# A change to a kernel

A Trainium2 kernel in Tile. Each change is traced through the code before it is run; then its result is given, and at the end why.

## The inputs

From the reference program:

~~~python
D_MODEL = 1024
BATCH = 1
SEQ = 256
DEPTH = 2
N_MIXERS = 3
D_HEAD = 64
ROT_DIM = D_HEAD // 4
ROPE_THETA = 500000.0
D_FF = 2816
PLE_DIM = 256
RMS_EPS = 1e-6
NEG_INF = -1e30
N_NORMS = 8
A_PAIRS = ((128, 1), (512, 4), (2048, 16))
A_HEADS = 8
A_BLOCK = 64
B_HEADS = 16
B_KV_HEADS = 4
B_RADIUS = 128
B_BLOCK = 128
C_HEADS = 16
GRID_W = 64
NA_ROWS = 8
NA_COLS = 16
NA_QC = 16
NA_KC = 2 * NA_QC
kernel_name = "hybrid_dilated_swa_natten_macaron"
_drawn_inputs = setup_inputs
def setup_inputs(seed: int = 0) -> dict:
    key = jax.random.key(seed)
    ks = jax.random.split(key, 16)
    f32 = jnp.float32
    def dense(k, shape, fan_in):
        return jax.random.normal(k, shape, f32) * (fan_in ** -0.5)
    n_a = len(range(0, DEPTH, N_MIXERS))
    n_b = len(range(1, DEPTH, N_MIXERS))
    n_c = len(range(2, DEPTH, N_MIXERS))
    ng = len(A_PAIRS)
    return {
        "x": jax.random.normal(ks[0], (BATCH, SEQ, D_MODEL), f32),
        "p": jax.random.normal(ks[1], (DEPTH, BATCH, SEQ, PLE_DIM), f32),
        "norm_g": 1.0 + 0.02 * jax.random.normal(ks[2], (DEPTH, N_NORMS, D_MODEL), f32),
        "ffn_wi": dense(ks[3], (DEPTH, 2, D_MODEL, 2 * D_FF), D_MODEL),
        "ffn_wo": dense(ks[4], (DEPTH, 2, D_FF, D_MODEL), D_FF),
        "ple_proj": dense(ks[5], (DEPTH, PLE_DIM, D_MODEL), PLE_DIM),
        "ple_gate": dense(ks[6], (DEPTH, D_MODEL, D_MODEL), D_MODEL),
        "a_wqkv": dense(ks[7], (n_a, D_MODEL, 3 * ng * A_HEADS * D_HEAD), D_MODEL),
        "a_wo": dense(ks[8], (n_a, A_HEADS * D_HEAD, D_MODEL), A_HEADS * D_HEAD),
        "b_wqkv": dense(ks[9], (n_b, D_MODEL, (B_HEADS + 2 * B_KV_HEADS) * D_HEAD), D_MODEL),
        "b_wo": dense(ks[10], (n_b, B_HEADS * D_HEAD, D_MODEL), B_HEADS * D_HEAD),
        "b_sink": 0.5 * jax.random.normal(ks[11], (n_b, B_HEADS), f32),
        "c_wqkv": dense(ks[12], (n_c, D_MODEL, 3 * C_HEADS * D_HEAD), D_MODEL),
        "c_wo": dense(ks[13], (n_c, C_HEADS * D_HEAD, D_MODEL), C_HEADS * D_HEAD),
        "c_rpb": 0.1 * jax.random.normal(ks[14], (n_c, C_HEADS, 2 * NA_ROWS - 1, 2 * NA_COLS - 1), f32),
    }
def setup_inputs(seed=0):
    import zlib
    import numpy as np
    out = dict(_drawn_inputs(seed))
    spreads = {}
    factors = {'b_sink': 8.0}
    for name, (base, spread) in spreads.items():
        noise = np.random.default_rng([zlib.crc32(name.encode()), seed]).standard_normal(out[name].shape)
        drawn = base * np.exp(spread * noise) if base else spread * noise
        out[name] = __import__('jax').numpy.asarray(drawn.astype(out[name].dtype))
    for name, factor in factors.items():
        out[name] = (out[name] * factor).astype(out[name].dtype)
    return out
~~~

## The kernel

This version passes the check below.

~~~python
from contextlib import ExitStack
import concourse.bass as bass
import concourse.tile as tile
from concourse import mybir
from concourse.masks import make_identity
from concourse._compat import with_exitstack
F32 = mybir.dt.float32
F32R = mybir.dt.float32r
I32 = mybir.dt.int32
AF = mybir.ActivationFunctionType
ALU = mybir.AluOpType
P = 128
D = 1024
KT = D // P
DFF = 2816
NJ = DFF // 256
DH = 64
EPS = 1e-6
PASSES = ((0, 0), (0, 1), (1, 0))
@with_exitstack
def trunk_kernel(ctx, tc, x, p, norm_g, ffn_wi, ffn_wo, ple_proj, ple_gate, a_wqkv, a_wo,
                 b_wqkv, b_wo, b_sink, rope, mask_a, mask_b, out):
    nc = tc.nc
    pool = lambda name, bufs, **kw: ctx.enter_context(tc.tile_pool(name=name, bufs=bufs, **kw))
    const = pool("const", 1)
    stat = pool("stat", 8)
    raws = pool("raws", 4)
    wts = pool("wts", 9)
    hgs = pool("hgs", 1)
    m4 = pool("m4", 11)
    w2 = pool("w2", 12)
    ps_y = pool("ps_y", 4, space=bass.MemoryType.PSUM)
    ps_a = pool("ps_a", 2, space=bass.MemoryType.PSUM)
    ps_t = pool("ps_t", 2, space=bass.MemoryType.PSUM)
    ident = const.tile([P, P], F32, name="ident")
    make_identity(nc, ident)
    h = [const.tile([P, D], F32, name=f"h{t}") for t in range(2)]
    def small():
        return stat.tile([P, 1], F32, name="small", tag="small", bufs=40)
    def w2_tile(shape, dt=F32):
        return w2.tile(shape, dt, name="w2t", tag="w2t")
    def m4_tile(shape, dt=F32):
        return m4.tile(shape, dt, name="m4t", tag="m4t")
    def bank(which, shape=(P, 512)):
        pl = {"y": ps_y, "a": ps_a, "t": ps_t}[which]
        return pl.tile(list(shape), F32, name=f"ps{which}", tag=f"ps{which}")
    def split(dst_hi, dst_lo, src):
        nc.scalar.copy(dst_hi, src)
        nc.vector.tensor_tensor(dst_lo, src, dst_hi.bitcast(F32), ALU.subtract)
    def weight(loads, later=False):
        raw = raws.tile([P, 1024], F32, name="raw", tag="raw")
        w = wts.tile([P, 2, 1024], F32R, name="w", tag="w")
        for dst, src in loads:
            nc.sync.dma_start(dst(raw), src)
        def halves():
            for i in range(0, 1024, 512):
                split(w[:, 0, i:i + 512], w[:, 1, i:i + 512], raw[:, i:i + 512])
            return w
        if later:
            return halves
        split(w[:, 0, :], w[:, 1, :], raw)
        return w
    def weight_kt2(src, c, cols, later=False):
        n = len(cols)
        wd = 512 // n
        v = src[c * 256:(c + 1) * 256, :].rearrange("(kt p) f -> p kt f", p=P)
        return weight([
            (lambda r, i=i: r.rearrange("p (kt f) -> p kt f", kt=2)[:, :, i * wd:(i + 1) * wd],
             v[:, :, c0:c0 + wd]) for i, c0 in enumerate(cols)], later)
    def weight_rows(src, k):
        return weight([(lambda r: r, src[k * P:(k + 1) * P, :])])
    def inv_rms(parts, factor):
        k = 256.0 / (3.0 * factor)
        accs = []
        for a in parts:
            junk = w2_tile([P, 512])
            s = small()
            nc.scalar.activation(junk, a, AF.Square, scale=k / 32.0, accum_out=s)
            accs.append(s)
        v, z0, t0, z1, t1, q, r = [small() for _ in range(7)]
        stt = nc.vector.scalar_tensor_tensor
        nc.vector.tensor_scalar(v, accs[0], accs[1], EPS * k * k, ALU.add, ALU.add)
        nc.vector.tensor_scalar(z0.bitcast(I32), v.bitcast(I32), -0.5, 1597463007.0 - 2.0 ** 31, ALU.mult, ALU.add)
        stt(t0, z0, z0, v, ALU.mult, ALU.mult)
        stt(z1, t0, -3.0, z0, ALU.add, ALU.mult)
        stt(t1, z1, z1, v, ALU.mult, ALU.mult)
        stt(q, t1, -40.0 / 3.0, t1, ALU.add, ALU.mult)
        stt(r, q, 80.0, z1, ALU.add, ALU.mult)
        return r
    def load_g(row):
        gb = const.tile([P, D], F32, name="gb", tag="gb", bufs=2)
        nc.sync.dma_start(gb, norm_g[row // 8, row % 8:row % 8 + 1, :].partition_broadcast(P))
        return gb
    class Act:
        def __init__(self, t, row):
            self.t, self.row, self.T = t, row, None
        def fin(self):
            if self.T is not None:
                return
            t = self.t
            self.T = hgs.tile([P, 2, D], F32R, name=f"hgT{t}", tag=f"hgT{t}")
            for q in range(2):
                pt = bank("t")
                for k in range(4):
                    kk = 4 * q + k
                    nc.tensor.transpose(pt[:, k * P:(k + 1) * P], h[t][:, kk * P:(kk + 1) * P], ident)
                hg = w2_tile([P, 4, P])
                nc.vector.tensor_tensor(hg, pt.rearrange("p (k q) -> p k q", k=4),
                                        gcol[:, 4 * q:4 * q + 4, self.row].unsqueeze(2).broadcast_to([P, 4, P]), ALU.mult)
                qs = slice(q * 512, (q + 1) * 512)
                split(self.T[:, 0, qs], self.T[:, 1, qs], hg.rearrange("p k q -> p (k q)"))
            self.rstd = inv_rms([h[t][:, 0:512], h[t][:, 512:1024]], 1.0)
    def boundary(t, y, gb, factor, row):
        yg = []
        for i in range(2):
            g = w2_tile([P, 512])
            nc.vector.tensor_tensor(g, y[i], gb[:, i * 512:(i + 1) * 512], ALU.mult)
            yg.append(g)
        r = inv_rms(y, factor)
        for i in range(2):
            s = slice(i * 512, (i + 1) * 512)
            nc.vector.scalar_tensor_tensor(h[t][:, s], yg[i], r, h[t][:, s], ALU.mult, ALU.add)
        if row is not None:
            return Act(t, row)
    def lhs(a, hl, k):
        return a.T[:, hl, k * P:(k + 1) * P]
    def nothing():
        pass
    def proj(ps, a, ws, mid=nothing, part=range(4)):
        a.fin()
        for c in part:
            for k in range(2):
                for n, (xh, wh) in enumerate(PASSES):
                    nc.tensor.matmul(ps, lhs(a, xh, 2 * c + k), ws[c][:, wh, k * 512:(k + 1) * 512],
                                     start=(c == 0 and k == 0 and n == 0), stop=(c == 3 and k == 1 and n == 2))
            if c == 1:
                mid()
    def rowprods(y, lhsf, ws, first=True, last=True, tail=2, after=None):
        n = len(ws)
        tail = min(tail, n) if last else 0
        def one(k, half):
            for i, (xh, wh) in enumerate(PASSES):
                nc.tensor.matmul(y[half], lhsf(k, xh), ws[k][:, wh, half * 512:(half + 1) * 512],
                                 start=(first and k == 0 and i == 0), stop=(last and k == n - 1 and i == 2))
        for k in range(n - tail):
            for half in range(2):
                one(k, half)
            if after:
                after(k)
        for half in range(2):
            for k in range(n - tail, n):
                one(k, half)
    def ffn(acts, wi, wo, gb, row, nxt, first=None):
        w1, w2s, sus, uT, y, fps = {}, {}, {}, {}, {}, {}
        if first:
            w1[0] = first
        def f1(t, j, mid=nothing, part=range(4)):
            if j not in w1:
                w1[j] = [weight_kt2(wi, c, (j * 256, DFF + j * 256)) for c in range(4)]
            if 0 in part:
                fps[t] = bank("a")
            ps = fps[t]
            proj(ps, acts[t], w1[j], mid, part)
            if 3 not in part:
                return
            su = w2_tile([P, 2, 256])
            nc.scalar.activation(su[:, 0, :], ps[:, 0:256], AF.Silu, scale=acts[t].rstd)
            nc.vector.scalar_tensor_tensor(su[:, 1, :], ps[:, 256:512], acts[t].rstd, su[:, 0, :],
                                           ALU.mult, ALU.mult)
            sus[t, j] = su
        def tr(t, j):
            su = sus.pop((t, j))
            pt = bank("t")
            for f in range(2):
                nc.tensor.transpose(pt[:, f * P:(f + 1) * P], su[:, 1, f * P:(f + 1) * P], ident)
            u = w2_tile([P, 2, 256], F32R)
            split(u[:, 0, :], u[:, 1, :], pt[:, 0:256])
            uT[t, j] = u
        def f2(t, j):
            if j not in w2s:
                w2s[j] = [weight_rows(wo, 2 * j + f) for f in range(2)]
            if j == 0:
                y[t] = [bank("y") for _ in range(2)]
            u = uT.pop((t, j))
            rowprods(y[t], lambda f, hl: u[:, hl, f * P:(f + 1) * P], w2s[j], j == 0, j == NJ - 1)
        f1(0, 0)
        f1(0, 1, acts[1].fin)
        tr(0, 0)
        f1(1, 0)
        tr(0, 1)
        f2(0, 0)
        f1(1, 1)
        tr(1, 0)
        f2(1, 0)
        for j in range(2, NJ - 1):
            f1(0, j)
            tr(1, j - 1)
            f1(1, j)
            tr(0, j)
            f2(0, j - 1)
            f2(1, j - 1)
        j = NJ - 1
        f1(0, j)
        tr(1, j - 1)
        f2(0, j - 1)
        tr(0, j)
        f1(1, j, part=(0, 1))
        f2(0, j)
        a0 = boundary(0, y[0], gb, 0.5, row)
        f1(1, j, part=(2, 3))
        f2(1, j - 1)
        nxt()
        tr(1, j)
        a0.fin()
        f2(1, j)
        a1 = boundary(1, y[1], gb, 0.5, row)
        return [a0, a1]
    rp = const.tile([P, 2, 32], F32, name="rp")
    def rope_(q, t, nh):
        v = q.rearrange("p (h d) -> p h d", d=DH)
        rt = w2_tile([P, 2, 8, 16])
        cc = rp[:, t, 0:16].unsqueeze(1).broadcast_to([P, nh, 16])
        sn = rp[:, t, 16:24].unsqueeze(1).broadcast_to([P, nh, 8])
        sp = rp[:, t, 24:32].unsqueeze(1).broadcast_to([P, nh, 8])
        a, b = rt[:, 0, 0:nh, :], rt[:, 1, 0:nh, :]
        nc.vector.tensor_tensor(b[:, :, 0:8], v[:, :, 8:16], sn, ALU.mult)
        nc.vector.tensor_tensor(b[:, :, 8:16], v[:, :, 0:8], sp, ALU.mult)
        nc.vector.tensor_tensor(a, v[:, :, 0:16], cc, ALU.mult)
        nc.vector.tensor_tensor(v[:, :, 0:16], a, b, ALU.add)
    def neg_scaled(a):
        r = small()
        nc.vector.tensor_scalar(r, a.rstd, -0.125, None, ALU.mult)
        return r
    def heads_T(src, dst, t, n):
        pt = bank("t")
        for i in range(n):
            nc.tensor.transpose(pt[:, i * P:(i + 1) * P], src[:, i * P:(i + 1) * P], ident)
        nc.scalar.copy(dst, pt[:, 0:n * P].rearrange("p (n q) -> p n q", n=n))
    def pv_out(o_ps, oT, slot):
        split(oT[:, 0, slot, :], oT[:, 1, slot, :], o_ps[:, 0:P])
    def transpose_p(sm_of, kts):
        pt = bank("t")
        for i, a in enumerate(kts):
            nc.tensor.transpose(pt[:, i * P:(i + 1) * P], sm_of(a), ident)
        pT = w2_tile([P, 4, P])
        nc.scalar.copy(pT, pt.rearrange("p (n q) -> p n q", n=4))
        return pT
    def out_proj(t, oTs, ws, y):
        rowprods(y, lambda k, hl: oTs[k // 4][:, hl, k % 4, :], ws)
    def mixer_a(acts, gb, row):
        msk = const.tile([P, 2, 512], F32, name="msk", tag="msk")
        nc.sync.dma_start(msk, mask_a.rearrange("(t p) k -> p t k", p=P))
        ns = {}
        def nscale(t):
            if t not in ns:
                ns[t] = neg_scaled(acts[t])
            return ns[t]
        V = {}
        qT, kT = {}, {}
        pend = []
        def flush():
            while pend:
                pend.pop()()
        def block(kind, g):
            ws = [weight_kt2(a_wqkv[0], c, ((kind * 3 + g) * 512,)) for c in range(4)]
            if kind == 2:
                dst = V[g] = m4_tile([P, 2, 512])
            else:
                dst = (qT, kT)[kind][g] = m4_tile([P, 4, 256])
            def one(t, mid=flush):
                ps = bank("a")
                proj(ps, acts[t], ws, mid)
                if kind == 2:
                    nc.scalar.activation(dst[:, t, :], ps, AF.Copy, scale=acts[t].rstd)
                    return
                q = w2_tile([P, 512])
                nc.scalar.activation(q, ps, AF.Copy, scale=nscale(t) if kind == 0 else acts[t].rstd)
                rope_(q, t, 8)
                pend.append(lambda: heads_T(q, dst[:, :, t * P:(t + 1) * P], t, 4))
            return one
        def scores(t, hd):
            rows = slice(64 * (hd % 2), 64 * (hd % 2) + 64)
            pr = hd // 2
            s = bank("y")
            qs = slice(t * P, (t + 1) * P)
            for g, (c0, ks) in enumerate(((0, slice(0, 256)), (256, qs), (384, qs))):
                n = ks.stop - ks.start
                nc.tensor.matmul(s[:, c0:c0 + n], qT[g][rows, pr, qs], kT[g][rows, pr, ks], start=True, stop=True)
            sm = w2_tile([P, 512])
            mn, den, rd = small(), small(), small()
            nc.vector.tensor_tensor_reduce(sm, s, msk[:, t, :], 1.0, 3e38, ALU.add, ALU.min, accum_out=mn)
            nc.scalar.activation(sm, sm, AF.Exp, scale=-1.0, bias=mn, accum_out=den)
            nc.vector.reciprocal(rd, den)
            nc.vector.tensor_scalar(sm, sm, rd, None, ALU.mult)
            return sm
        oT, o_ps = {}, {}
        pTs = {}
        def trans(t, hd):
            sm = sms.pop((t, hd))
            pTs[t, hd] = transpose_p(lambda i: sm[:, i * P:(i + 1) * P], range(4))
        def values(t, hd):
            pT = pTs.pop((t, hd))
            if hd % 2 == 0:
                o_ps[t] = bank("a")
            rows = slice(64 * (hd % 2), 64 * (hd % 2) + 64)
            for i, (g, kt) in enumerate(((0, 0), (0, 1), (1, t), (2, t))):
                nc.tensor.matmul(o_ps[t][rows, 0:P], V[g][:, kt, hd * DH:(hd + 1) * DH], pT[:, i, :],
                                 start=(i == 0), stop=(i == 3))
            if hd == 0:
                oT[t] = m4_tile([P, 2, 4, P], F32R)
            if hd % 2 == 1:
                pv_out(o_ps[t], oT[t], hd // 2)
        b0 = block(2, 0)
        b0(0)
        b1 = block(2, 1)
        b1(0, acts[1].fin)
        b0(1)
        b1(1)
        for g in range(3):
            for kind in range(2):
                b = block(kind, g)
                b(0)
                b(1)
        b = block(2, 2)
        b(0)
        sms = {}
        units = [(t, hd) for t in range(2) for hd in range(8)]
        def score(n):
            if n < len(units):
                sms[units[n]] = scores(*units[n])
        b(1, lambda: [score(n) for n in range(2)])
        return attend(units, score, trans, values, 2,
                      [lambda k=k: weight_rows(a_wo[0], k) for k in range(4)],
                      lambda t: [oT[t]], gb, row)
    def attend(units, score, trans, values, done, wload, oTs, gb, row):
        ahead = 4
        for n in range(done, ahead):
            score(n)
        trans(*units[0])
        res, ws = [], []
        def finish(t):
            if not ws:
                ws.extend(f() for f in wload)
            y = [bank("y") for _ in range(2)]
            out_proj(t, oTs(t), ws, y)
            res.append(boundary(t, y, gb, 1.0, row))
        for n, u in enumerate(units):
            score(n + ahead)
            if n + 1 < len(units):
                trans(*units[n + 1])
            values(*u)
            if n == 8:
                finish(0)
        res[0].fin()
        finish(1)
        return res
    def mixer_b(acts, gb, row):
        msk = const.tile([P, 2, 512], F32, name="msk", tag="msk")
        nc.sync.dma_start(msk[:, :, 0:256], mask_b.rearrange("(t p) k -> p t k", p=P))
        nsk = const.tile([P, 16], F32, name="nsk")
        nc.sync.dma_start(nsk, b_sink[0:1, :].partition_broadcast(P))
        nc.vector.tensor_scalar(nsk, nsk, -1.0, None, ALU.mult)
        ns = {}
        def nscale(t):
            if t not in ns:
                ns[t] = neg_scaled(acts[t])
            return ns[t]
        V = m4_tile([P, 2, 256])
        kT = m4_tile([P, 2, 256])
        qT = [m4_tile([P, 4, 256]) for _ in range(2)]
        pend = []
        def flush():
            while pend:
                pend.pop()()
        def kv_block():
            ws = [weight_kt2(b_wqkv[0], c, (1024,)) for c in range(4)]
            def one(t, mid=flush):
                ps = bank("a")
                proj(ps, acts[t], ws, mid)
                k = w2_tile([P, 512])
                nc.scalar.activation(k[:, 0:256], ps[:, 0:256], AF.Copy, scale=acts[t].rstd)
                nc.scalar.activation(V[:, t, :], ps[:, 256:512], AF.Copy, scale=acts[t].rstd)
                rope_(k[:, 0:256], t, 4)
                pend.append(lambda: heads_T(k, kT[:, :, t * P:(t + 1) * P], t, 2))
            return one
        def q_block(a):
            ws = [weight_kt2(b_wqkv[0], c, (a * 512,)) for c in range(4)]
            def one(t, mid=flush):
                ps = bank("a")
                proj(ps, acts[t], ws, mid)
                q = w2_tile([P, 512])
                nc.scalar.activation(q.rearrange("p (i u d) -> p u i d", u=2, d=DH),
                                     ps.rearrange("p (u i d) -> p u i d", u=2, d=DH),
                                     AF.Copy, scale=nscale(t))
                rope_(q, t, 8)
                pend.append(lambda: heads_T(q, qT[a][:, :, t * P:(t + 1) * P], t, 4))
            return one
        def scores(t, un):
            a, ih, u = un // 4, un // 2 % 2, un % 2
            s = bank("y")
            sm = w2_tile([P, 2, 257])
            mn = stat.tile([P, 2], F32, name="pair", tag="pair", bufs=12)
            den = stat.tile([P, 2], F32, name="pair", tag="pair", bufs=12)
            rd = stat.tile([P, 2], F32, name="pair", tag="pair", bufs=12)
            rows = slice(64 * u, 64 * u + 64)
            hd0 = 8 * a + 4 * u + 2 * ih
            for i in range(2):
                nc.tensor.matmul(s[:, i * 256:(i + 1) * 256], qT[a][rows, 2 * ih + i, t * P:(t + 1) * P],
                                 kT[rows, a, :], start=True, stop=True)
            nc.vector.tensor_copy(sm[:, :, 256], nsk[:, hd0:hd0 + 2])
            for i in range(2):
                nc.vector.tensor_tensor_reduce(sm[:, i, 0:256], s[:, i * 256:(i + 1) * 256], msk[:, t, 0:256], 1.0,
                                               nsk[:, hd0 + i:hd0 + i + 1], ALU.add, ALU.min,
                                               accum_out=mn[:, i:i + 1])
                nc.scalar.activation(sm[:, i, :], sm[:, i, :], AF.Exp, scale=-1.0, bias=mn[:, i:i + 1],
                                     accum_out=den[:, i:i + 1])
            nc.vector.reciprocal(rd, den)
            for i in range(2):
                nc.vector.tensor_scalar(sm[:, i, 0:256], sm[:, i, 0:256], rd[:, i:i + 1], None, ALU.mult)
            return sm
        oT, o_ps = {}, {}
        pTs = {}
        def trans(t, un):
            sm = sms.pop((t, un))
            pTs[t, un] = transpose_p(lambda n: sm[:, n // 2, (n % 2) * P:(n % 2 + 1) * P], range(4))
        def values(t, un):
            a, ih, u = un // 4, un // 2 % 2, un % 2
            pT = pTs.pop((t, un))
            if u == 0:
                o_ps[t] = bank("a")
            kv = 2 * a + u
            for i in range(2):
                for kt in range(2):
                    nc.tensor.matmul(o_ps[t][64 * u:64 * u + 64, i * P:(i + 1) * P], V[:, kt, kv * DH:(kv + 1) * DH],
                                     pT[:, 2 * i + kt, :], start=(kt == 0), stop=(kt == 1))
            if un % 4 == 0:
                oT[t, a] = m4_tile([P, 2, 4, P], F32R)
            if u == 1:
                o = oT[t, a]
                split(o[:, 0, 2 * ih:2 * ih + 2, :].rearrange("p n q -> p (n q)"),
                      o[:, 1, 2 * ih:2 * ih + 2, :].rearrange("p n q -> p (n q)"), o_ps[t][:, 0:256])
        def wo_pair(k):
            a, i = divmod(k, 4)
            r0 = (8 * a + i) * DH
            return weight([(lambda r, u=u: r[64 * u:64 * u + 64, :], b_wo[0, r0 + 256 * u:r0 + 256 * u + 64, :])
                           for u in range(2)])
        b0 = kv_block()
        b0(0)
        b1 = q_block(0)
        b1(0, acts[1].fin)
        b0(1)
        b1(1)
        b = q_block(1)
        b(0)
        units = [(t, un) for t in range(2) for un in range(8)]
        sms = {}
        def score(n):
            if n < len(units):
                sms[units[n]] = scores(*units[n])
        b(1, lambda: [score(n) for n in range(2)])
        flush()
        return attend(units, score, trans, values, 2, [lambda k=k: wo_pair(k) for k in range(8)],
                      lambda t: [oT[t, 0], oT[t, 1]], gb, row)
    def emb_load(layer):
        pin = w2_tile([P, 2, 256])
        load_tokens([pin[:, t, :] for t in range(2)], p[layer, 0])
        def prep():
            pt = bank("t")
            for k in range(2):
                for t in range(2):
                    c0 = k * 256 + t * P
                    nc.tensor.transpose(pt[:, c0:c0 + P], pin[:, t, k * P:(k + 1) * P], ident)
            pT = m4_tile([P, 2, 512], F32R)
            split(pT[:, 0, :], pT[:, 1, :], pt)
            return pT
        return prep
    def emb(layer, pT):
        ws = [weight_rows(ple_proj[layer], k) for k in range(2)]
        e = []
        for t in range(2):
            ps = [bank("a") for _ in range(2)]
            rowprods(ps, lambda k, hl: pT[:, hl, k * 256 + t * P:k * 256 + (t + 1) * P], ws)
            et = m4_tile([P, D])
            for i in range(2):
                nc.scalar.activation(et[:, i * 512:(i + 1) * 512], ps[i], AF.Copy, scale=0.5)
            e.append(et)
        return e
    def ple(acts, e, layer, gb, row):
        ws, res = [], []
        for t in range(2):
            acts[t].fin()
            if not ws:
                ws = [weight_rows(ple_gate[layer], k) for k in range(8)]
            z = [bank("y") for _ in range(2)]
            if t == 0:
                rowprods(z, lambda k, hl: lhs(acts[0], hl, k), ws,
                         after=lambda k: acts[1].fin() if k == 5 else None)
            else:
                rowprods(z, lambda k, hl: lhs(acts[1], hl, k), ws, tail=2 if row is not None else 8,
                         after=lambda k: res[0].fin() if k == 5 and row is not None else None)
            r = small()
            nc.vector.tensor_scalar(r, acts[t].rstd, 0.5, None, ALU.mult)
            vs = []
            for i in range(2):
                s = slice(i * 512, (i + 1) * 512)
                th = w2_tile([P, 512])
                nc.scalar.activation(th, z[i], AF.Tanh, scale=r)
                nc.vector.scalar_tensor_tensor(e[t][:, s], th, 1.0, e[t][:, s], ALU.add, ALU.mult)
                vs.append(e[t][:, s])
            res.append(boundary(t, vs, gb, 1.0, row))
            if row is None:
                store_tokens(t)
        return res
    def load_tokens(dsts, src):
        v = src.rearrange("(m r) d -> r m d", r=4)
        for t in range(2):
            for s in range(2):
                nc.sync.dma_start(dsts[t][64 * s:64 * s + 64, :], v[2 * t + s])
    def store_tokens(t):
        v = out[0].rearrange("(m r) d -> r m d", r=4)
        for s in range(2):
            nc.sync.dma_start(v[2 * t + s], h[t][64 * s:64 * s + 64, :])
    v = x[0].rearrange("(m r) d -> r m d", r=4)
    for r in range(2):
        nc.sync.dma_start(h[0][64 * r:64 * r + 64, :], v[r])
    gall = m4_tile([16, D])
    nc.sync.dma_start(gall, norm_g.rearrange("l n d -> (l n) d"))
    first = [weight_kt2(ffn_wi[0, 0], c, (0, DFF), later=True) for c in range(4)]
    for r in range(2):
        nc.sync.dma_start(h[1][64 * r:64 * r + 64, :], v[2 + r])
    gcol = const.tile([P, KT, 16], F32, name="gcol")
    pt = bank("t")
    for k in range(KT):
        nc.tensor.transpose(pt[:, 16 * k:16 * k + 16], gall[:, k * P:(k + 1) * P], ident[0:16, 0:16])
    nc.vector.tensor_copy(gcol.rearrange("p k n -> p (k n)"), pt[:, 0:16 * KT])
    acts = [Act(t, 0) for t in range(2)]
    acts[0].fin()
    first = [f() for f in first]
    load_tokens([rp[:, t, :] for t in range(2)], rope)
    for layer in range(2):
        b = 8 * layer
        acts = ffn(acts, ffn_wi[layer, 0], ffn_wo[layer, 0], load_g(b + 1), b + 2, nothing, None if layer else first)
        acts = (mixer_a if layer == 0 else mixer_b)(acts, load_g(b + 3), b + 4)
        box = []
        prep = emb_load(layer)
        acts = ffn(acts, ffn_wi[layer, 1], ffn_wo[layer, 1], load_g(b + 5), b + 6,
                   lambda: box.append(emb(layer, prep())))
        acts = ple(acts, box[0], layer, load_g(b + 7), b + 8 if layer == 0 else None)
_INS = ['x', 'p', 'norm_g', 'ffn_wi', 'ffn_wo', 'ple_proj', 'ple_gate', 'a_wqkv', 'a_wo', 'b_wqkv', 'b_wo', 'b_sink']
_OUT = (1, 256, 1024)
def _tables():
    import numpy as np
    n = 256
    pos = np.arange(n, dtype=np.float32)
    inv = np.float32(500000.0) ** (-np.arange(0, 16, 2, dtype=np.float32) / np.float32(16))
    ang = pos[:, None] * inv[None, :].astype(np.float32)
    c, s = np.cos(ang).astype(np.float32), np.sin(ang).astype(np.float32)
    rope = np.concatenate([c, c, -s, s], axis=1)
    order = np.concatenate([np.arange(r, n, 4) for r in range(4)])
    rel = order[None, :] - order[:, None]
    big = np.float32(1e30)
    zero = np.float32(0.0)
    own = np.stack([np.arange(128) + 128 * (i // 128) for i in range(n)])
    orel = np.take_along_axis(rel, own, axis=1)
    ma = np.concatenate([
        np.where(np.abs(rel) <= 64, zero, big),
        np.where((orel % 4 == 0) & (np.abs(orel) <= 256), zero, big),
        np.where((orel % 16 == 0) & (np.abs(orel) <= 1024), zero, big)], axis=1).astype(np.float32)
    mb = np.where(np.abs(rel) <= 128, zero, big).astype(np.float32)
    return {"rope": rope, "mask_a": ma, "mask_b": mb}
def kernel(**inputs):
    import numpy as _np
    import concourse.bacc as _bacc
    import concourse.tile as _tile
    from concourse.bass_utils import run_bass_kernel_spmd as _run
    nc = _bacc.Bacc("TRN2", target_bir_lowering=False, num_devices=1)
    arrays, args = {}, []
    for name, a in [(n, inputs[n]) for n in _INS] + list(_tables().items()):
        a = _np.ascontiguousarray(a)
        arrays[f"in_{name}_dram"] = a
        args.append(nc.dram_tensor(f"in_{name}_dram", a.shape, mybir.dt.from_np(a.dtype), kind="ExternalInput").ap())
    args.append(nc.dram_tensor("out_dram", _OUT, F32, kind="ExternalOutput").ap())
    with _tile.TileContext(nc) as tc:
        trunk_kernel(tc, *args)
    r = _run(nc, [arrays], core_ids=[0])
    return r.results[0]["out_dram"]
~~~

## The check

Each version is built for the chip and then run in the instruction-level simulator with its race detector on. The run must end, and the outputs must be finite and agree with the reference within bounds. A version can fail by a data race, a semaphore race, a deadlock, NaN or inf, wrong values, a read of memory that it has not written, or a refusal by the build. The simulator fills memory that was never written with NaN and refuses most reads of bytes that still belong to an earlier tile. Tile gives a tile its slot at its first write; tiles of one tag take their slots in the order in which the code first writes them, while other ready work may be reordered; a deadlock over slots is found when the kernel is built. The race detector takes semaphore waits and drains, with what follows from them, as order. Queue order serves between TensorE's matmuls and transposes, except in the row-tile case below; on another engine it does not order a compute instruction's write after an earlier compute instruction's read, whatever the distance. It also counts as data races, when nothing orders them, two engines on one PSUM bank and 32-partition quadrant, reads included; two matmuls from different row tiles of one tiling mode into one bank and quadrant; and two Pool instructions in which different Q7 cores both read or both write the same 16 partitions, the cores being counted from each operand's start partition. A wait on an engine's compute instruction covers its earlier compute instructions. Most reads of SBUF or PSUM bytes last written under another tensor's name are refused, padding included.

## Change 1, to the kernel above

~~~diff
--- before.py
+++ after.py
@@ -16,6 +16,8 @@
 NJ = DFF // 256
 DH = 64
 EPS = 1e-6
+LO = 512
+WARM = 9
 PASSES = ((0, 0), (0, 1), (1, 0))
 @with_exitstack
 def trunk_kernel(ctx, tc, x, p, norm_g, ffn_wi, ffn_wo, ple_proj, ple_gate, a_wqkv, a_wo,
@@ -58,7 +60,9 @@
             return w
         if later:
             return halves
-        split(w[:, 0, :], w[:, 1, :], raw)
+        nc.scalar.copy(w[:, 0, :], raw)
+        for i in range(0, 1024, LO):
+            nc.vector.tensor_tensor(w[:, 1, i:i + LO], raw[:, i:i + LO], w[:, 0, i:i + LO].bitcast(F32), ALU.subtract)
         return w
     def weight_kt2(src, c, cols, later=False):
         n = len(cols)
@@ -93,12 +97,13 @@
         return gb
     class Act:
         def __init__(self, t, row):
-            self.t, self.row, self.T = t, row, None
+            self.t, self.row, self.T, self._rstd = t, row, None, None
         def fin(self):
             if self.T is not None:
                 return
             t = self.t
             self.T = hgs.tile([P, 2, D], F32R, name=f"hgT{t}", tag=f"hgT{t}")
+            hgs_ = []
             for q in range(2):
                 pt = bank("t")
                 for k in range(4):
@@ -107,9 +112,16 @@
                 hg = w2_tile([P, 4, P])
                 nc.vector.tensor_tensor(hg, pt.rearrange("p (k q) -> p k q", k=4),
                                         gcol[:, 4 * q:4 * q + 4, self.row].unsqueeze(2).broadcast_to([P, 4, P]), ALU.mult)
+                hgs_.append(hg)
+            for q, hg in enumerate(hgs_):
                 qs = slice(q * 512, (q + 1) * 512)
                 split(self.T[:, 0, qs], self.T[:, 1, qs], hg.rearrange("p k q -> p (k q)"))
-            self.rstd = inv_rms([h[t][:, 0:512], h[t][:, 512:1024]], 1.0)
+        @property
+        def rstd(self):
+            if self._rstd is None:
+                hh = h[self.t]
+                self._rstd = inv_rms([hh[:, 0:512], hh[:, 512:1024]], 1.0)
+            return self._rstd
     def boundary(t, y, gb, factor, row):
         yg = []
         for i in range(2):
@@ -126,8 +138,15 @@
         return a.T[:, hl, k * P:(k + 1) * P]
     def nothing():
         pass
-    def proj(ps, a, ws, mid=nothing, part=range(4)):
+    def proj(ps, a, ws, mid=nothing, part=range(4), hi_first=False):
         a.fin()
+        if hi_first:
+            order = [(kk, 0) for kk in range(8)] + [(kk, n) for kk in range(8) for n in (1, 2)]
+            for i, (kk, n) in enumerate(order):
+                xh, wh = PASSES[n]
+                nc.tensor.matmul(ps, lhs(a, xh, kk), ws[kk // 2][:, wh, (kk % 2) * 512:(kk % 2 + 1) * 512],
+                                 start=(i == 0), stop=(i == 23))
+            return
         for c in part:
             for k in range(2):
                 for n, (xh, wh) in enumerate(PASSES):
@@ -150,17 +169,17 @@
         for half in range(2):
             for k in range(n - tail, n):
                 one(k, half)
-    def ffn(acts, wi, wo, gb, row, nxt, first=None):
+    def ffn(acts, wi, wo, g_row, row, nxt, first=None):
         w1, w2s, sus, uT, y, fps = {}, {}, {}, {}, {}, {}
         if first:
-            w1[0] = first
+            w1[0] = first[0]
         def f1(t, j, mid=nothing, part=range(4)):
             if j not in w1:
                 w1[j] = [weight_kt2(wi, c, (j * 256, DFF + j * 256)) for c in range(4)]
             if 0 in part:
                 fps[t] = bank("a")
             ps = fps[t]
-            proj(ps, acts[t], w1[j], mid, part)
+            proj(ps, acts[t], w1[j], mid, part, first is not None and t == 0 and j == 0)
             if 3 not in part:
                 return
             su = w2_tile([P, 2, 256])
@@ -185,6 +204,8 @@
             rowprods(y[t], lambda f, hl: u[:, hl, f * P:(f + 1) * P], w2s[j], j == 0, j == NJ - 1)
         f1(0, 0)
         f1(0, 1, acts[1].fin)
+        if first:
+            first[1].close()
         tr(0, 0)
         f1(1, 0)
         tr(0, 1)
@@ -199,6 +220,10 @@
             tr(0, j)
             f2(0, j - 1)
             f2(1, j - 1)
+            if j == 2:
+                gb = load_g(g_row)
+                if first:
+                    load_tokens([rp[:, t, :] for t in range(2)], rope)
         j = NJ - 1
         f1(0, j)
         tr(1, j - 1)
@@ -332,7 +357,7 @@
         return attend(units, score, trans, values, 2,
                       [lambda k=k: weight_rows(a_wo[0], k) for k in range(4)],
                       lambda t: [oT[t]], gb, row)
-    def attend(units, score, trans, values, done, wload, oTs, gb, row):
+    def attend(units, score, trans, values, done, wload, oTs, gb, row, flush=nothing):
         ahead = 4
         for n in range(done, ahead):
             score(n)
@@ -346,6 +371,8 @@
             res.append(boundary(t, y, gb, 1.0, row))
         for n, u in enumerate(units):
             score(n + ahead)
+            if n == 1:
+                flush()
             if n + 1 < len(units):
                 trans(*units[n + 1])
             values(*u)
@@ -458,9 +485,8 @@
             if n < len(units):
                 sms[units[n]] = scores(*units[n])
         b(1, lambda: [score(n) for n in range(2)])
-        flush()
         return attend(units, score, trans, values, 2, [lambda k=k: wo_pair(k) for k in range(8)],
-                      lambda t: [oT[t, 0], oT[t, 1]], gb, row)
+                      lambda t: [oT[t, 0], oT[t, 1]], gb, row, flush)
     def emb_load(layer):
         pin = w2_tile([P, 2, 256])
         load_tokens([pin[:, t, :] for t in range(2)], p[layer, 0])
@@ -478,11 +504,15 @@
         ws = [weight_rows(ple_proj[layer], k) for k in range(2)]
         e = []
         for t in range(2):
-            ps = [bank("a") for _ in range(2)]
-            rowprods(ps, lambda k, hl: pT[:, hl, k * 256 + t * P:k * 256 + (t + 1) * P], ws)
             et = m4_tile([P, D])
             for i in range(2):
-                nc.scalar.activation(et[:, i * 512:(i + 1) * 512], ps[i], AF.Copy, scale=0.5)
+                ps = bank("a")
+                for k in range(2):
+                    for n, (xh, wh) in enumerate(PASSES):
+                        nc.tensor.matmul(ps, pT[:, xh, k * 256 + t * P:k * 256 + (t + 1) * P],
+                                         ws[k][:, wh, i * 512:(i + 1) * 512],
+                                         start=(k == 0 and n == 0), stop=(k == 1 and n == 2))
+                nc.scalar.activation(et[:, i * 512:(i + 1) * 512], ps, AF.Copy, scale=0.5)
             e.append(et)
         return e
     def ple(acts, e, layer, gb, row):
@@ -518,32 +548,45 @@
                 nc.sync.dma_start(dsts[t][64 * s:64 * s + 64, :], v[2 * t + s])
     def store_tokens(t):
         v = out[0].rearrange("(m r) d -> r m d", r=4)
-        for s in range(2):
-            nc.sync.dma_start(v[2 * t + s], h[t][64 * s:64 * s + 64, :])
+        for i in range(2):
+            for s in range(2):
+                c = slice(i * 512, (i + 1) * 512)
+                nc.sync.dma_start(v[2 * t + s][:, c], h[t][64 * s:64 * s + 64, c])
     v = x[0].rearrange("(m r) d -> r m d", r=4)
-    for r in range(2):
-        nc.sync.dma_start(h[0][64 * r:64 * r + 64, :], v[r])
     gall = m4_tile([16, D])
     nc.sync.dma_start(gall, norm_g.rearrange("l n d -> (l n) d"))
+    for i in range(2):
+        for r in range(2):
+            nc.sync.dma_start(h[0][64 * r:64 * r + 64, i * 512:(i + 1) * 512], v[r][:, i * 512:(i + 1) * 512])
     first = [weight_kt2(ffn_wi[0, 0], c, (0, DFF), later=True) for c in range(4)]
     for r in range(2):
         nc.sync.dma_start(h[1][64 * r:64 * r + 64, :], v[2 + r])
     gcol = const.tile([P, KT, 16], F32, name="gcol")
-    pt = bank("t")
-    for k in range(KT):
-        nc.tensor.transpose(pt[:, 16 * k:16 * k + 16], gall[:, k * P:(k + 1) * P], ident[0:16, 0:16])
-    nc.vector.tensor_copy(gcol.rearrange("p k n -> p (k n)"), pt[:, 0:16 * KT])
     acts = [Act(t, 0) for t in range(2)]
-    acts[0].fin()
-    first = [f() for f in first]
-    load_tokens([rp[:, t, :] for t in range(2)], rope)
+    E = mybir.EngineType
+    start = ExitStack()
+    start.enter_context(tc.manual_schedule(engines={E.PE}))
+    with tc.manual_schedule(engines={E.DVE, E.Activation}):
+        warm = small()
+        nc.vector.memset(warm, 0.0)
+        nc.scalar.activation(warm, warm, AF.Silu)
+        pw = bank("a")
+        for i in range(WARM):
+            nc.tensor.matmul(pw[:, 0:P], ident, ident, start=True, stop=True)
+        pt = bank("t")
+        for k in range(KT):
+            nc.tensor.transpose(pt[:, 16 * k:16 * k + 16], gall[:, k * P:(k + 1) * P], ident[0:16, 0:16])
+        nc.vector.tensor_copy(gcol.rearrange("p k n -> p (k n)"), pt[:, 0:16 * KT])
+        acts[0].fin()
+        first = [f() for f in first]
+        acts[0].rstd
     for layer in range(2):
         b = 8 * layer
-        acts = ffn(acts, ffn_wi[layer, 0], ffn_wo[layer, 0], load_g(b + 1), b + 2, nothing, None if layer else first)
+        acts = ffn(acts, ffn_wi[layer, 0], ffn_wo[layer, 0], b + 1, b + 2, nothing, None if layer else (first, start))
         acts = (mixer_a if layer == 0 else mixer_b)(acts, load_g(b + 3), b + 4)
         box = []
         prep = emb_load(layer)
-        acts = ffn(acts, ffn_wi[layer, 1], ffn_wo[layer, 1], load_g(b + 5), b + 6,
+        acts = ffn(acts, ffn_wi[layer, 1], ffn_wo[layer, 1], b + 5, b + 6,
                    lambda: box.append(emb(layer, prep())))
         acts = ple(acts, box[0], layer, load_g(b + 7), b + 8 if layer == 0 else None)
 _INS = ['x', 'p', 'norm_g', 'ffn_wi', 'ffn_wo', 'ple_proj', 'ple_gate', 'a_wqkv', 'a_wo', 'b_wqkv', 'b_wo', 'b_sink']
~~~

### Trace

1. The hunks in diff order.
- Constants `LO`, `WARM`.
- `weight`: one whole-row copy into `w[:,0,:]`, then subtracts of 512 columns (tags `raw`, `w`).
- `Act`: both `hg` tiles are made before the splits (tag `w2t`, banks "t"); `rstd` becomes a lazy property (tag `small`).
- `proj`: `hi_first` order, one bank "a".
- `ffn`: takes `g_row`, unpacks `first`, closes `start` after `f1(0, 1)`, loads `gb` and the rope at j == 2.
- `attend`: new `flush` argument, called at n == 1.
- `mixer_b`: the `flush()` before `attend` is removed and passed in instead.
- `emb`: one bank "a" per half.
- `store_tokens` and the `h[0]` loads: column halves.
- Prologue: manual schedules, warm-up matmuls, `gcol`.

2. `weight`. Does each subtract follow its copy? `w[:, 1, i:i + LO]` reads `w[:, 0, i:i + LO]`, written by the scalar copy of all 1024 columns; i = 0 and 512 cover the row. Tile orders the read after the write. The `later` path keeps `split`. Closed.

3. `Act.fin`. Two banks "t" (bufs 2) hold q = 0 and q = 1, and each is read by its own `tensor_tensor` before the splits. Two `hg` tiles are live where one was, out of 12 `w2t` slots. At the mixer's `res[0].fin()` the score loop has ended, so few others are live. Closed.

4. Lazy `rstd`. Could `h[t]` have been updated before the first access? In `ffn` the first access is the `su` activation of `f1(t, 0)`, while `boundary(t)` comes after j = 10. In the mixers it is the first block's activation, and `boundary` runs in `finish`. In `ple`, `acts[t].rstd` is read before `boundary(t, vs, ...)`. `boundary` writes only its own t. Every access is on the unmodified `h[t]`. Closed.

5. `hi_first`. `order` has 8 + 16 = 24 entries; start at i = 0, stop at i = 23, one accumulation group over the same bank and columns. Only `first is not None and t == 0 and j == 0` selects it, with `mid` nothing and the full `part`, so nothing is skipped by the early `return`. Closed.

6. `ffn` arguments. `first[0]` is the weight list and `first[1]` the stack. `range(2, NJ - 1)` is 2..9, so j == 2 runs and `gb` is bound before `boundary(0, y[0], gb, ...)`. `rp` is loaded there in layer 0, ahead of the first `rope_` in `mixer_a`. Closed.

7. Prologue. `warm` is set by `memset` before the Silu. `pw` is written and never read, and its nine fp32 matmuls are complete groups of 128 columns. `gcol` is copied out before `acts[0].fin()` uses it. The PE order is warm-up, `gcol` transposes, `fin` transposes, then the projection; DVE and ACT are traced in the same dataflow order, so no cycle shows. How `manual_schedule` works inside is not printed.

8. `emb`. For each i: six matmuls into one bank, start at k = 0, n = 0, stop at k = 1, n = 2, then an activation reads it. Four groups in all rotate over two banks. `store_tokens` covers 2 × 512 columns and both row halves. Closed.

9. `mixer_b` and `flush`: who writes `qT[1]` before its first read? The only writer is the deferred `pend.append(lambda: heads_T(q, qT[a][:, :, t * P:(t + 1) * P], t, 4))` with a = 1. The content of `pend` by trip:
- `b0(0)`: [k t0].
- `b1(0, acts[1].fin)`: no flush; [k t0, q0 t0].
- `b0(1)`: mid flush empties it; then [k t1].
- `b1(1)`: flush; then [q0 t1].
- `b = q_block(1); b(0)`: flush; then [q1 t0].
- `b(1, lambda: [score(n) ...])`: the mid is the scores, not the flush; then [q1 t0, q1 t1].

At this point `kT` and `qT[0]` are complete, and nothing has written any byte of `qT[1]`. The removed `flush()` stood exactly here.

10. `attend` by hand with the new placement. `done` = 2, `ahead` = 4: `score(2)` and `score(3)` are un 2 and 3, so `a = un // 4` = 0, reading `qT[0]`. `trans(*units[0])` is harmless. Then n = 0: `score(n + ahead)` is `score(4)`, and `units[4]` = (0, 4). In `scores`, a = 4 // 4 = 1, ih = 0, u = 0, and the matmul operand is `qT[a][rows, 2 * ih + i, t * P:(t + 1) * P]` = `qT[1][0:64, 0, 0:128]`, then index 1. `if n == 1` is false, so `flush` has not been called.

11. Does something else save it? At n = 1, `score(5)` also runs before the `if n == 1: flush()` line, and un = 5 reads `qT[1][64:128, ...]`. Only afterwards do the two `heads_T` write `qT[1]`. The write is later in code order, so Tile sees a read followed by a write; it would order the write after the read, not before. A tile takes its slot at its first write, so at the read `qT[1]` has no content under its name. Timing or reordering cannot repair this, because the dependency follows the traced order.

12. Could `mixer_a` meet the same? It passes no `flush`, and its last `pend` entry (g = 2, kind 1, t = 1) is emptied by the default mid of `block(2, 2)`'s `b(0)` before any scores. Closed.

13. Weighing. Only steps 9 to 11 stay open: `score(4)` in layer 1 reads `qT[1]` one trip before the flush that would fill it, on every schedule. No data race arises from it, since read and later write stay ordered. Finite wrong values are unlikely because unwritten or earlier-tile bytes are refused. The forecast is a read of memory not yet written, in `scores(0, 4)` of `mixer_b`.

Verdict before the run: it reads memory that it has not written, or goes out of bounds (chance of passing: 3 in 100).

### Result

The version read memory that it had not written, or went out of bounds.

~~~text
RuntimeError: Attempt to read data for sbuf tensor m4t_6732 (id: 1053) accessed memory that's potentially conflicting with
  - m4t_2490 (line 45, id: 367)
~~~

## Trying a fix

Step 10 found it: the read of `m4t_6732`, in all likelihood `qT[1]`, is the one made by `score(4)`; its bytes still carry `m4t_2490`, an earlier `m4t` tile. The repair must put `flush()` before `score(4)`, and can keep it inside `attend`.

~~~diff
--- before.py
+++ after.py
@@ -371,7 +371,7 @@
             res.append(boundary(t, y, gb, 1.0, row))
         for n, u in enumerate(units):
+            if n == 0:
+                flush()
             score(n + ahead)
-            if n == 1:
-                flush()
             if n + 1 < len(units):
                 trans(*units[n + 1])
~~~

Both `heads_T` calls now write `qT[1]` before `score(4)`; units 0 to 3 read only `qT[0]`. At the flush about seven `w2t` tiles are live, two `q`, four `sm` and one `pT`, of 12 slots, and banks "t" rotate over two. `mixer_a` still passes `nothing`. The remaining risk is a later fault in layer 1 or a race report that the early stop hid; layer 0 has run the shared code. Chance of passing: 88 in 100.

The patched version passed the check.

The pass confirms that flushing ahead of `score(4)` suffices in the simulator; the patched version was not run on a chip. The patch cures the fault. It keeps `flush` in `attend` but gives up one trip of delay: both `heads_T` calls now precede `score(4)`, `trans` of unit 1 and `values` of unit 0. The t = 1 half is first read by `score(12)`, at n = 8. No other place needs mending.

## Why change 1 failed

The rule, from the check's statement, is that for most reads the bytes must be written under a tile's own name before they are read; a write that comes later in the code cannot supply an earlier read. Before the change, the `flush()` just before `attend` wrote `qT[1]` ahead of every `scores` call that reads it.

A chip would be harmed: by the code's order, units 4 and 5 of t = 0 would take scores from leftover bytes (not run).

The trace in hindsight. The verdict before the run was right. Steps 9 and 10 decided it and hold: the hand count of `pend`, ending at [q1 t0, q1 t1], and `score(4)` giving a = 1. Step 11 rightly adds that `score(5)` also precedes the flush. Step 4 passes over one access: in the first `ffn` of layer 0, `rstd` of t = 0 is first read by the prologue's `acts[0].rstd`, not in `f1(0, 0)`; `h[0]` is unmodified there too, so its conclusion stands. Step 7 rested on the unprinted inside of `manual_schedule`; the patched version keeps that prologue and passed. Its pass also settles the doubts of steps 2 to 8 for the check, and no second fault showed.

To carry over. When a flush of deferred writes moves into a loop that prefetches, list what is still pending and find the first prefetched index that reads it, counting the look-ahead (here n + 4) and the order of calls within the trip.
